# A change to a kernel

A Trainium2 kernel in raw Bass. Each change is traced through the code before it is run; then its result is given, and at the end why.

## The inputs

From the reference program:

~~~python
D_MODEL = 2048
BATCH = 1
SEQ = 256
DEPTH = 1
CHUNK = 64
HEAD_DIM = 64
D_MIX = D_MODEL
A_WIDTH = D_MIX // 4
B_WIDTH = D_MIX // 4
C_WIDTH = D_MIX // 4
D_WIDTH = D_MIX - A_WIDTH - B_WIDTH - C_WIDTH
A_HEADS = A_WIDTH // HEAD_DIM
B_HEADS = B_WIDTH // HEAD_DIM
C_HEADS = C_WIDTH // (2 * HEAD_DIM)
A_DECAY_LORA = 64
A_ICLR_LORA = 64
A_GATE_LORA = 128
B_LEFT_CHUNKS = 8
B_BAND = (B_LEFT_CHUNKS + 1) * CHUNK
REL_CLIP = 128
T5_BUCKETS = 32
T5_MAX_DIST = 128
Q_BLOCK = 128
CONV_WIDTH = 3
N_GROUPS = 4
EXPERTS_PER_GROUP = 8
N_EXPERTS = N_GROUPS * EXPERTS_PER_GROUP
TOP_K_IN_GROUP = 2
EXPERT_HIDDEN = 256
RMS_EPS = 1e-6
RWKV_GN_EPS = 64e-5
SUBLN_EPS = 1e-5
NEG_INF = -1e30
A_COLS = 3 * A_WIDTH + A_DECAY_LORA + A_ICLR_LORA + A_GATE_LORA
B_COLS = 3 * B_WIDTH
C_COLS = 3 * C_WIDTH
D_COLS = 3 * D_WIDTH
IN_COLS = A_COLS + B_COLS + C_COLS + D_COLS
kernel_name = "hybrid_parallel_heads_streaming_encoder"
~~~

The reference program's inputs, by name, type and shape:

~~~text
x: float32 [1, 256, 2048]
w_in: float32 [1, 2048, 6400]
w_out: float32 [1, 2048, 2048]
norm_mix: float32 [1, 2048]
norm_ffn: float32 [1, 2048]
norm_final: float32 [2048]
rwkv_mu: float32 [1, 1792]
rwkv_w0: float32 [1, 512]
rwkv_w2: float32 [1, 64, 512]
rwkv_a0: float32 [1, 512]
rwkv_a2: float32 [1, 64, 512]
rwkv_g2: float32 [1, 128, 512]
rwkv_k_k: float32 [1, 512]
rwkv_k_a: float32 [1, 512]
rwkv_r_k: float32 [1, 8, 64]
rwkv_gn_w: float32 [1, 512]
rwkv_gn_b: float32 [1, 512]
band_rel_bias: float32 [1, 8, 257]
t5_rel_bias: float32 [32, 4]
diff_lambda_q1: float32 [1, 64]
diff_lambda_k1: float32 [1, 64]
diff_lambda_q2: float32 [1, 64]
diff_lambda_k2: float32 [1, 64]
diff_subln_w: float32 [1, 128]
conv_w: float32 [1, 3, 512]
router_group_w: float32 [1, 2048, 4]
router_group_b: float32 [1, 4]
router_expert_w: float32 [1, 2048, 32]
router_expert_b: float32 [1, 32]
expert_w_gate: float32 [1, 32, 2048, 256]
expert_w_up: float32 [1, 32, 2048, 256]
expert_w_down: float32 [1, 32, 256, 2048]
~~~

## The kernel

This version passes the check below. Parts that the changes do not touch are left out, as marked.

~~~python
from contextlib import ExitStack
import math
import numpy as np
import concourse.bass as bass
from concourse import mybir
P = 128
SEQ, DM = 256, 2048
NM = SEQ // P
KT = DM // P
CH = 64
HD = 64
AW = DM // 4
AT = AW // P
A_COLS = 3 * AW + 64 + 64 + 128
IN_COLS = A_COLS + 9 * AW
U = 256
NU_IN = IN_COLS // U
NU_OUT = DM // U
NG_IN = 4 * NU_IN
NG = 4 * (NU_IN + NU_OUT)
NA = A_COLS // U
LEAD, NHI = 3, 4
NGR, NEX, EH = 4, 8, 256
NW = 8
CAP = 64
NPAIR = NEX // 2
ROUNDS = SEQ // CAP
REL = 128
T5B = 32
SPAN = SEQ + P
NEG = -1e30
LAM_INIT = 0.8 - 0.6 * math.exp(-0.3 * 0)
DECAY_C = math.exp(-0.5)
def t5_onehot():
    starts = [(-255, 15), (-90, 14), (-63, 13), (-45, 12), (-31, 11), (-22, 10), (-15, 9), (-11, 8),
              (-7, 7), (-6, 6), (-5, 5), (-4, 4), (-3, 3), (-2, 2), (-1, 1), (0, 0), (1, 17), (2, 18),
              (3, 19), (4, 20), (5, 21), (6, 22), (7, 23), (8, 24), (12, 25), (16, 26), (23, 27),
              (32, 28), (46, 29), (64, 30), (91, 31)]
    t = np.zeros((T5B, SPAN), np.float32)
    for n, (r, b) in enumerate(starts):
        end = starts[n + 1][0] if n + 1 < len(starts) else SPAN - 255
        t[b, r + 255:min(end, SPAN - 255) + 255] = 1.0
    return t
def constants():
    i, j = np.arange(P)[:, None], np.arange(P)[None, :]
    ident = np.eye(P)
# ... lines 47 to 57 left out
    before = i < j
# ... lines 59 to 62 left out
def build(nc, A, out):
    f32, f32r, i32 = mybir.dt.float32, mybir.dt.float32r, mybir.dt.int32
    ALU, ACT, AX = mybir.AluOpType, mybir.ActivationFunctionType, mybir.AxisListType.X
    ctx = ExitStack()
    with ctx:
        def sb(name, shape, dt=f32):
            return ctx.enter_context(nc.sbuf_tensor(name, shape, dt))
        def sem(name):
            return ctx.enter_context(nc.semaphore(name))
        KB = 256
# ... lines 73 to 75 left out
        def at_r(name, kb, *shape):
            return nc.alloc_sbuf_tensor_at(name, [P] + list(shape), f32r, offset=arena_base + int(kb * 1024))
        def at(kb, *shape):
            n = int(np.prod(shape))
            part, (lo, up) = next((a, b) for a, b in zip(arena, parts) if b[0] <= kb < b[1])
            assert kb * KB + n <= up * KB
            v = part[:, int((kb - lo) * KB):int((kb - lo) * KB) + n]
            names = " ".join(f"d{i}" for i in range(len(shape)))
            if len(shape) == 1:
                return v
            return v.rearrange(f"p ({names}) -> p {names}", **{f"d{i}": s for i, s in enumerate(shape) if i})
        ring = at(0, 2, 4, 4 * U)
        ring_r = at_r("ring_r", 0, 2, 4, 4 * U)
        hi = at_r("hi", 32, NHI, 4 * U)
        xTr = at_r("xTr", 48, 2, KT, SEQ)
        yTr = at_r("yTr", 80, 2, 4 * AT, SEQ)
        xs, xn, gain1 = at(112, NM, DM), at(128, NM, DM), at(144, DM)
        relt, relx = at(80, 2 * REL + 1)[0:8, :], at(82, 512)[0:8, :]
        t5h, t5x = at(84, SPAN)[0:T5B, :], at(86, SPAN)[0:4, :]
        lamv = at(88, 4, HD)
        mA = at(112, 14, SEQ)
        r_, k_, v_ = mA[:, 0:4, :], mA[:, 4:8, :], mA[:, 8:12, :]
        decay, chunk_start, Pc = at(126, AT, SEQ), at(130, AT, SEQ), at(134, AT, SEQ)
        Pprev, Pinv = chunk_start, decay
        kk, iclr, kmod = at(138, AT, SEQ), at(142, AT, SEQ), at(146, AT, SEQ)
        bh, kh = iclr, kmod
        AR = at(150, AT, 2, SEQ)
# ... lines 103 to 105 left out
        NK = at(126, 2, 8, 2, 2, CH)
        X, XT = at(100, 2, 8, CH), at(104, 2, 8, CH)
        T1, CT = at(80, 2, 8, CH), at(96, 2, 8, CH)
        H2 = at(96, NM, 8, HD)
        S = [at(84, AT, 2 * HD), at(86, AT, 2 * HD)]
# ... lines 111 to 114 left out
        EX = at(126, 2, 2, 3 * P)
        PT = at(132, 2, 3, P)
# ... lines 117 to 126 left out
        NCONST = 2 * CH + 8 * CH + 3 * P + CAP + NEX
        const = sb("const", [P, NCONST])
        o = 0
        def cut(n):
            nonlocal o
            o += n
            return const[:, o - n:o]
        ident = cut(P)
# ... lines 135 to 138 left out
        headones, before, slot_ix = cut(P), cut(P), cut(CAP)
# ... lines 140 to 157 left out
        st = sb("st", [P, 64])
# ... lines 159 to 178 left out
        bank = [ctx.enter_context(nc.psum_tensor(f"bank{i}", [P, 512], f32)) for i in range(8)]
        K, PJ = bank[:6], bank[6:]
        rel_dram = nc.dram_tensor("rel_scratch", [8, 512], f32)
        t5_dram = nc.dram_tensor("t5_scratch", [4, SPAN], f32)
        x_ld = [sem(f"x_ld{m}") for m in range(NM)]
        gain_ld, par_ld, par2_ld, par3_ld, const_ld = (sem(n) for n in ("gain_ld", "par_ld", "par2_ld", "par3_ld", "const_ld"))
        ring_ld = [[sem(f"ring_ld{s}_{h}") for h in range(2)] for s in range(2)]
        moe_ld = [sem(f"moe_ld{s}") for s in range(NW)]
        x2_ld, gain2_ld, gain3_ld, out_st = sem("x2_ld"), sem("gain2_ld"), sem("gain3_ld"), sem("out_st")
        rel_st, bias_ld = sem("rel_st"), sem("bias_ld")
        dve, act_, pool_ = sem("dve_step"), sem("act_step"), sem("pool_step")
        names = """lam_exp masked hi_done lo_done gran_used pj_evac mix1 mixA
            halves_zero knorm_done prep var_ready rstd_done xs_done xt_ready xhi_done xlo_done
            pool_ones tanhA sgA lora_ps lora_ev kkn_ps g_ev decay_done scan_ready
            prep_done nat_ps nat_ev gram_ps gram_ev n_ev bon_ps bon_ev ct_done t1_ps t1_ev xu_ps xu_ev
            g_ps gs_ev u_ps us_ev s_ps s_ev y_ps ynat_done yt_ps yhi_done ylo_done kr_done relx_done t5_ps t5_ev
            gnw_done sc_ps sm_done ex_done pn_done pt_ps pt_ev o_ps osq_done yc_done oT_ps dconv0 dconv1
            wo_ev x2g_done sq_done hi2_done lo2_done tx_ps txa_ev txb_ev lgm_ps logit_dif exp_done goh_done h_half
            rank_ps total_ps keys_done cw_done coef_half route_done low_used high_used sel_done ga_ps ga_ev coef_ps coef_ev th_done h_done
            hT_ps hT_ev yg_hi yg_lo selT_ps selT_ev sct_ps sct_ev sq3_done go""".split()
        s = {n: sem(n) for n in names}
        class Steps:
            def __init__(self, eng, own):
                self.eng, self.own, self.count = eng, own, {}
            def __call__(self, ins, signal=None):
                g = signal if signal is not None else self.own
                self.count[g] = self.count.get(g, 0) + 1
                ins.then_inc(g, 1)
                self.eng.wait_ge(g, self.count[g])
        ctx.enter_context(nc.allow_non_contiguous_dma(reason="parameter vectors of a few KiB"))
        block = ctx.enter_context(nc.Block())
# ... lines 210 to 212 left out
        NU_GROUP = 3 * NEX
        assert NU_GROUP % NW == 0
        NUQ = 12
        def landed(k):
            return 16 * (k // NW + 1)
        LAND = 16 * NU_GROUP // NW
        CREDIT = NW // 2
        def used_up(k):
            return "low_used" if k % 2 == 0 else "high_used"
        w_in_v = A["w_in"].rearrange("l (p t) n -> p (l t) n", t=KT)
        w_out_v = A["w_out"].rearrange("l (t p) n -> p (l t) n", p=P)
        wg_v, wu_v = (A[n].rearrange("l (g h a s) (p t) n -> (l g) h s a p (t n)", g=NGR, h=2, a=2, s=2, t=KT)
                      for n in ("expert_w_gate", "expert_w_up"))
        wd_v = A["expert_w_down"].rearrange("l (g h a s) (p k) n -> (l g) h s a p (k n)", g=NGR, h=2, a=2, s=2, p=P)
        x_v = A["x"].rearrange("b (m p) d -> (b m) p d", p=P)
        out_v = out.rearrange("b (m p) d -> (b m) p d", p=P)
        def bc(v, n=P):
            return bass.AP(v.tensor, v.offset, [[0, n]] + [list(a) for a in v.ap])
        def cols(v):
            return v.rearrange("l (t p) -> p (l t)", p=P)
        def backwards(t):
            return t.rearrange("p (m t) -> p m t", m=NM)[:, :, ::-1]
        def backwards2(t):
            return t.rearrange("p a (m t) -> p a m t", m=NM)[:, :, :, ::-1]
        YA, YB, YC, YD0, YD1 = 2, 6, 10, 11, 12
        NBH, NCH = 8, 4
        def maps(i):
            return 1 if i < NBH else 2
        def sm_count(i):
            return 3 * sum(maps(n) for n in range(i + 1))
        def pt_bank(i):
            return K[2 + i % 2] if i < NBH else K[4]
        @block.sync
        def _(sp):
            for m in range(NM):
                sp.dma_start(xs[:, m, :], x_v[m]).then_inc(x_ld[m], 16)
            def moe_unit(g, k):
                h, u = k // NUQ, k % NUQ
                dst, ld = wslot[k % NW], moe_ld[k % NW]
                src = (wg_v, wu_v)[u % 4 // 2][g][h][u // 4][u % 2] if u < 8 else wd_v[g][h][(u - 8) // 2][u % 2]
                sp.dma_start(dst, src).then_inc(ld, 16)
            for n in range(NU_IN + NU_OUT):
                for half in range(2):
# ... lines 256 to 261 left out
                    else:
# ... lines 263 to 265 left out
                        src = w_out_v[:, t0:t0 + KT // 4, nb * 2 * U:(nb + 1) * 2 * U]
                    sp.dma_start(dst, src).then_inc(ring_ld[n % 2][half], 16)
                if n == NU_IN + 1:
                    for m in range(NM):
# ... lines 270 to 292 left out
            sp.wait_ge(s["ga_ev"], more * (8 * NGR * (ROUNDS - 1) + 4) + 8 * NGR)
            sp.dma_start(gain3, bc(A["norm_final"])).then_inc(gain3_ld, 16)
            for m in range(NM):
                for half in range(2):
# ... lines 297 to 300 left out
        NPAR = 18
        @block.gpsimd
        def _(pool):
            step = Steps(pool, pool_)
            G = nc.gpsimd
# ... lines 306 to 317 left out
            def rsqrt(t):
                pool.wait_ge(s["var_ready"], step.count.get(s["rstd_done"], 0) + 1)
                half = mhalf[:, 0:1]
                if len(t.shape) == 3:
                    half = half.unsqueeze(2)
                step(G.tensor_tensor(t, t, half.to_broadcast(list(t.shape)), ALU.pow), s["rstd_done"])
            step(G.memset(mhalf[:, :], -0.5))
            step(G.memset(zeros[:, :].bitcast(f32), 0.0), s["pool_ones"])
            step(G.memset(ones[:, :], 1.0), s["pool_ones"])
            early = len(loads) // 4
            for dst, src in loads[:early]:
                pool.dma_start(dst, src).then_inc(par_ld, 16)
            rsqrt(st[:, 0:1])
            for dst, src in loads[early:2 * early]:
                pool.dma_start(dst, src).then_inc(par_ld, 16)
            rsqrt(st[:, 1:2])
            for dst, src in loads[2 * early:]:
                pool.dma_start(dst, src).then_inc(par_ld, 16)
            pool.dma_start(rb[:, 0:NGR], bc(A["router_group_b"][0])).then_inc(par2_ld, 16)
            pool.dma_start(rb[:, NGR:36], bc(A["router_expert_b"][0])).then_inc(par2_ld, 16)
            pool.wait_ge(s["relx_done"], 3)
            pool.dma_start(rel_dram[:, :], relx[:, :]).then_inc(rel_st, 16)
            pool.wait_ge(s["t5_ev"], 1)
            pool.dma_start(t5_dram[:, :], t5x[:, :]).then_inc(rel_st, 16)
            pool.wait_ge(rel_st, 32)
            for m in range(NM):
                w = P * (m + 1)
                pool.dma_start(biasB[:, :, P * m:P * m + w],
                               bass.AP(rel_dram, P - P * m, [[1, P], [512, 8], [1, w]])).then_inc(bias_ld, 16)
                pool.dma_start(biasC[:, :, P * m:P * m + w],
                               bass.AP(t5_dram, P - P * m, [[1, P], [SPAN, 4], [1, w]])).then_inc(bias_ld, 16)
            pool.wait_ge(s["lora_ps"], 1)
            pool.dma_start(gnw[:, :], bc(A["rwkv_gn_w"][0])).then_inc(par3_ld, 16)
            pool.dma_start(gnb[:, :], bc(A["rwkv_gn_b"][0])).then_inc(par3_ld, 16)
            pool.wait_ge(s["gram_ev"], 8)
            for i in range(10):
                if i >= 2:
                    pool.wait_ge(s["t1_ps"], i - 1)
                step(G.tensor_tensor(CT[:, i % 2], NK[:, i % 2, :, 0, 0, :],
                                     m_levt[:, i // 2 + 1:i // 2 + 2, :].to_broadcast([P, 8, CH]), ALU.mult), s["ct_done"])
            pool.wait_ge(par3_ld, 32)
            pool.wait_ge(s["bon_ev"], 1)
            pool.wait_ge(s["nat_ev"], 6)
            pool.wait_ge(s["g_ev"], 2)
            pool.wait_ge(s["t1_ps"], 10)
            for m in range(NM):
                step(G.tensor_tensor(H2[:, m], nat[:, 2, m, :].rearrange("p (h v) -> p h v", h=8),
# ... lines 365 to 371 left out
            for i in range(NCH):
                rsqrt(cst[:, :, 1:2])
            pool.wait_ge(s["pj_evac"], 3 + 19 - NA)
            b_, c_, h_ = (Dq[:, 0, i] for i in range(3))
            step(G.memset(Du[:, :, 0:2], 0.0))
# ... lines 377 to 382 left out
            step(G.tensor_tensor(c_, c_, b_, ALU.mult), s["dconv0"])
            pool.wait_ge(s["ylo_done"], YC)
            pool.dma_start(gain2, bc(A["norm_ffn"][0])).then_inc(gain2_ld, 16)
            pool.dma_start(rw[:, :, 0:NGR], A["router_group_w"].rearrange("l (t p) g -> p (l t) g", t=KT)).then_inc(par2_ld, 16)
            pool.dma_start(rw[:, :, NGR:36], A["router_expert_w"].rearrange("l (t p) g -> p (l t) g", t=KT)).then_inc(par2_ld, 16)
            rsqrt(st[:, 0:NM])
            for m in range(NM):
                rsqrt(st[:, m:m + 1])
        @block.scalar
        def _(act):
            step = Steps(act, act_)
            A_ = nc.scalar.activation
            def copy(dst, src, signal=None, **kw):
                step(A_(dst, src, ACT.Copy, **kw), signal)
            act.dma_start(gain1, bc(A["norm_mix"][0])).then_inc(gain_ld, 16)
            act.dma_start(const[:, :], A["const"]).then_inc(const_ld, 16)
            for b in range(8):
                act.wait_ge(s["xt_ready"], b + 1)
                A_(xTr[:, 0, 2 * b:2 * b + 2, :], K[b % 6][:, :].rearrange("p (t n) -> p t n", t=2),
                   ACT.Copy).then_inc(s["xhi_done"], 1)
            B_dst = [backwards2(qB[:, 0:2]), backwards2(qB[:, 2:4]), kB[:, 0:2], kB[:, 2:4],
                     vB[:, :, 0:U], vB[:, :, U:2 * U]]
            C_dst = [backwards2(qC[:, 0:2]), backwards2(qC[:, 2:4]), kC[:, 0:2], kC[:, 2:4],
                     vC[:, :, 0:U], vC[:, :, U:2 * U]]
            D_dst = [Dq[:, i // 3, i % 3] for i in range(6)]
            def evac(n):
                act.wait_ge(s["gran_used"], 4 * n + 4)
                i = (n - NA) % 6
                src = PJ[n % 2][:, :]
# ... lines 412 to 425 left out
            pos = {"split": 0, "pe": 0}
            def split_hi():
                g = pos["split"]
                if g == NG:
                    return
                pos["split"] += 1
                n, q = divmod(g, 4)
                act.wait_ge(ring_ld[n % 2][q // 2], 16 * (n // 2 + 1))
                if g >= NHI:
                    act.wait_ge(s["gran_used"], g - NHI + 1)
                A_(hi[:, g % NHI, :], ring[:, n % 2, q, :], ACT.Copy).then_inc(s["hi_done"], 1)
            def advance(k):
                for _ in range(k):
                    split_hi()
                    pos["pe"] += 1
                    n = (pos["pe"] - 1) // 4 - 1
                    if pos["pe"] % 4 == 1 and NA <= n < NU_IN:
                        evac(n)
            def keep(n):
                act.wait_ge(s["gran_used"], 4 * n + 4)
                if n == 0:
                    act.wait_ge(s["prep"], 1)
                for h in range(2):
                    i = 2 * order[n] + h
                    A_(mA[:, i, :], PJ[n % 2][:, h * SEQ:(h + 1) * SEQ], ACT.Copy,
                       scale=omu[:, i:i + 1]).then_inc(s["mix1"], 1)
            for _ in range(LEAD):
                split_hi()
            advance(4)
            keep(0)
            act.wait_ge(s["mixA"], 2)
            step(A_(mA[0:64, 12, :], mA[0:64, 12, :], ACT.Tanh), s["tanhA"])
            step(A_(mA[:, 13, :], mA[:, 13, :], ACT.Tanh, scale=0.5), s["tanhA"])
            advance(4)
            keep(1)
            act.wait_ge(s["t5_ps"], 1)
            copy(t5x[:, :], K[5][0:4, 0:SPAN], s["t5_ev"])
            advance(4)
            keep(2)
            act.wait_ge(s["lora_ps"], 1)
            act.wait_ge(s["prep"], 7)
            for c in range(AT):
                step(A_(decay[:, c, :], K[c // 2][:, (c % 2) * SEQ:(c % 2 + 1) * SEQ], ACT.Tanh,
# ... lines 469 to 514 left out
            def exps(i):
                act.wait_ge(s["sm_done"], sm_count(i))
                for j in range(maps(i)):
                    for m in range(NM):
                        lo, up = P * m, P * m + P * (m + 1)
                        E = EX[:, i % 2, j, lo:up]
                        step(A_(E, E, ACT.Exp, bias=nmx[:, i % 2, j, m:m + 1], accum_out=rsum[:, i % 2, j, m:m + 1]),
                             s["ex_done"])
            def probs_copy(i):
                act.wait_ge(s["pt_ps"], i + 1)
                if i >= 2:
                    act.wait_ge(s["o_ps"], i - 1)
                copy(PT[:, i % 2], pt_bank(i)[:, 0:3 * P].rearrange("p (a b) -> p a b", a=3), s["pt_ev"])
            def out_high(p):
                act.wait_ge(s["o_ps"], 2 * p + 2)
                copy(backwards(yTr[:, 0, 4 + p, :]), K[4 + p % 2][:, 0:SEQ].rearrange("p (m t) -> p m t", m=NM),
                     s["yhi_done"])
            def squares(i):
                act.wait_ge(s["o_ps"], NBH + i + 1)
                if i >= 1:
                    act.wait_ge(s["yc_done"], i)
                for m in range(NM):
                    step(A_(sq_junk, K[5][:, m * P:(m + 1) * P], ACT.Square, accum_out=cst[:, m, 0:1]), s["osq_done"])
            def out_high_c(i):
                act.wait_ge(s["oT_ps"], i + 1)
                copy(backwards(yTr[:, 0, 8 + i, :]), K[5][:, SEQ:2 * SEQ].rearrange("p (m t) -> p m t", m=NM),
                     s["yhi_done"])
# ... lines 542 to 566 left out
            def square_block(nb):
                for m in range(NM):
                    act.wait_ge(s["wo_ev"], 2 * nb + m + 1)
                    cells = slice(32 * nb, 32 * nb + 32)
                    step(A_(hi2[:, m, :, cells], x2[:, m, nb * 512:(nb + 1) * 512].rearrange("p (t q) -> p t q", t=KT),
                            ACT.Square, accum_out=ssq[:, m, nb:nb + 1]), s["sq_done"])
            def rows_high(nb):
                for m in range(NM):
                    act.wait_ge(s["x2g_done"], 2 * nb + m + 1)
                    copy(hi2[:, m, :, 32 * nb:32 * nb + 32], x2g[:, m, :].rearrange("p (q t) -> p t q", t=KT), s["hi2_done"])
            def logit_rows(nb):
                act.wait_ge(s["tx_ps"], nb + 1)
                if nb >= 1:
                    act.wait_ge(s["lgm_ps"], nb)
                copy(xTn[0], PJ[0][:, :].rearrange("p (j n) -> p j n", j=2), s["txa_ev"])
# ... lines 582 to 596 left out
            def selT_copy(q, par):
                act.wait_ge(s["selT_ps"], q + 1)
                A_(SelT[:, par], bank[1][:, 0:2 * P].rearrange("p (m n) -> p m n", m=2),
                   ACT.Copy).then_inc(s["selT_ev"], 1)
            def xg_copy(q, b, bk):
                act.wait_ge(s["ga_ps"], q * 4 + (b + 1))
                A_(xg[:, 4 * b:4 * b + 4, :], bk[:, :].rearrange("p (t n) -> p t n", t=4),
                   ACT.Copy).then_inc(s["ga_ev"], 1)
            def y_high(q, n, dst):
                A_(dst, bank[4 + n][:, :], ACT.Copy).then_inc(s["yg_hi"], 1)
            def quad(q, i, h, first=False, last=False):
                def tanh(st_):
                    for n in ("low_used", "high_used"):
                        act.wait_ge(s[n], i * (NU_GROUP // 2) + (CREDIT + NUQ // 2 * h + 2 * st_ + 2))
                    act.wait_ge(s["coef_ev"], q + 1)
                    A_(th[:, st_, :], bank[2 + st_][:, 0:EH], ACT.Tanh, scale=coef[:, h, 2:3]).then_inc(s["th_done"], 1)
                def hT_copy(st_):
                    act.wait_ge(s["hT_ps"], q * 2 + (st_ + 1))
                    A_(hT[:, st_], bank[0][:, 0:2 * P].rearrange("p (a b) -> p a b", a=2),
                       ACT.Copy).then_inc(s["hT_ev"], 1)
                if not first:
                    for n in (2, 3):
# ... lines 619 to 657 left out
                    step(A_(sq_dump, x2[:, m, n * 512:(n + 1) * 512], ACT.Square, accum_out=ssq[:, m, n:n + 1]), s["sq3_done"])
        @block.tensor
        def _(pe):
            MM = nc.tensor.matmul
            def T(dst, src):
                return nc.tensor.transpose(dst, src, ident)
            pe.sem_inc(s["low_used"], CREDIT)
            pe.sem_inc(s["high_used"], CREDIT)
            pe.wait_ge(const_ld, 16)
            for b in range(8):
                if b >= 6:
                    pe.wait_ge(s["xlo_done"], b - 5)
                for m in range(NM):
                    if b == 0:
                        pe.wait_ge(s["xs_done"], m + 1)
                    for t in (2 * b, 2 * b + 1):
                        ins = T(K[b % 6][:, (t % 2) * SEQ + m * P:(t % 2) * SEQ + (m + 1) * P], xn[:, m, t * P:(t + 1) * P])
                ins.then_inc(s["xt_ready"], 1)
            pos = {"g": 0}
            def clear(b_):
                MM(b_[:, :], zeros[:, :], xTr[:, 0, 0:2, :], start=True, stop=False)
            def clear_half(b_, n):
                MM(b_, zeros[:, 0:CH].bitcast(f32), nat[:, 2, 0, 0:n], start=True, stop=False)
            pe.wait_ge(s["pool_ones"], 2)
            def in_granule(n, q):
                if n == 0:
                    pe.wait_ge(s["xlo_done"], 2 * q + 2)
                elif q == 0 and n >= 2:
                    if n - 2 < NA:
                        pe.wait_ge(s["mixA"], 2 * (n - 1))
                    else:
                        pe.wait_ge(s["pj_evac"], n - 1 - NA)
                if q == 0:
                    clear(PJ[n % 2])
                g = 4 * n + q
                wh = hi[:, g % NHI, :].rearrange("p (t c) -> p t c", t=4)
                wl = ring_r[:, n % 2, q, :].rearrange("p (t c) -> p t c", t=4)
                for h in range(2):
                    half = slice(h * P, (h + 1) * P)
                    for tt in range(4):
                        t = 4 * q + tt
                        if order[n] in natural:
                            pairs = [(xTr[:, a, t, half], w[:, tt, :]) for a, w in ((0, wh), (1, wh), (0, wl))]
                        else:
                            pairs = [(w[:, tt, half], xTr[:, a, t, :]) for w, a in ((wh, 0), (wh, 1), (wl, 0))]
                        for k, (a, b) in enumerate(pairs):
                            ins = MM(PJ[n % 2][:, h * U:(h + 1) * U], a, b, start=False,
                                     stop=h == 1 and q == 3 and tt == 3 and k == 2)
                return ins
# ... lines 707 to 723 left out
            def granules(k):
                for _ in range(k):
                    g = pos["g"]
                    pos["g"] += 1
                    n, q = divmod(g, 4)
                    pe.wait_ge(s["lo_done"], g + 1)
                    ins = in_granule(n, q) if n < NU_IN else out_granule(n, q)
                    ins.then_inc(s["gran_used"], 1)
            granules(8)
            pe.wait_ge(par_ld, 16 * NPAR)
            pe.wait_ge(s["xlo_done"], 8)
            MM(K[5][0:4, 0:SPAN], t5t[:, :], t5h, start=True, stop=True).then_inc(s["t5_ps"], 1)
            granules(4)
            pe.wait_ge(s["t5_ev"], 1)
            pe.wait_ge(s["tanhA"], 2)
            for c in range(AT):
                MM(K[c // 2][:, (c % 2) * SEQ:(c % 2 + 1) * SEQ], lora[0:64, c * P:(c + 1) * P], mA[0:64, 12, :],
                   start=True, stop=True)
                MM(K[2 + c // 2][:, (c % 2) * SEQ:(c % 2 + 1) * SEQ], lora[64:128, c * P:(c + 1) * P],
                   mA[64:128, 12, :], start=True, stop=True)
# ... lines 744 to 760 left out
            ins.then_inc(s["bon_ps"], 1)
            pe.wait_ge(s["knorm_done"], 2)
            for i, src in enumerate((bh, kh, v_)):
                if i == 2:
# ... lines 765 to 770 left out
            def place(h):
                return h % 2, slice(HD * (h % 2), HD * (h % 2) + HD), h // 2
            def chunk(a):
                return slice(CH * a, CH * a + CH)
# ... lines 775 to 846 left out
            pe.wait_ge(s["xu_ev"], 18)
            pe.wait_ge(s["halves_zero"], 2)
            for c in range(4):
                m, rows = c // 2, chunk(c % 2)
                tok = slice(c * CH, c * CH + CH)
                S_ = S[(c - 1) % 2]
# ... lines 853 to 913 left out
            def transpose_probs(i):
                pe.wait_ge(s["pn_done"], i + 1)
                if i == NBH:
                    pe.wait_ge(s["ylo_done"], YB - 1)
                elif i > NBH:
                    pe.wait_ge(s["pt_ev"], i)
                elif i >= 2:
                    pe.wait_ge(s["pt_ev"], i - 1)
                for k in range(3):
                    ins = T(pt_bank(i)[:, k * P:(k + 1) * P], EX[:, i % 2, 0, k * P:(k + 1) * P])
                ins.then_inc(s["pt_ps"], 1)
            def values(i):
                pe.wait_ge(s["pt_ev"], i + 1)
                pt = PT[:, i % 2]
                if i < NBH:
# ... lines 929 to 934 left out
                    MM(o_[:, P:2 * P], v_[:, 0, :], pt[:, 1, :], start=True, stop=False)
                    MM(o_[:, P:2 * P], v_[:, 1, :], pt[:, 2, :], start=False, stop=True).then_inc(s["o_ps"], 1)
                else:
                    h = i - NBH
# ... lines 939 to 943 left out
            def transpose_out(i):
                pe.wait_ge(s["yc_done"], i + 1)
                for m in range(NM):
                    ins = T(K[5][:, SEQ + m * P:SEQ + (m + 1) * P], yc[:, m, :])
                ins.then_inc(s["oT_ps"], 1)
# ... lines 949 to 968 left out
            def rows_transpose(nb):
                if nb == 0:
                    pe.wait_ge(s["pj_evac"], NU_IN - NA)
                else:
                    pe.wait_ge(s["txa_ev"], nb)
                    pe.wait_ge(s["txb_ev"], nb)
                for m in range(NM):
                    pe.wait_ge(s["x2g_done"], 2 * nb + m + 1)
                    for j in range(4):
                        ins = T(PJ[j // 2][:, (j % 2) * SEQ + m * P:(j % 2) * SEQ + (m + 1) * P], x2g[:, m, j * P:(j + 1) * P])
                ins.then_inc(s["tx_ps"], 1)
            def logits(nb):
                if nb == 0:
                    pe.wait_ge(par2_ld, 16 * 4)
                pe.wait_ge(s["txa_ev"], nb + 1)
                for j in range(4):
                    if j == 2:
                        pe.wait_ge(s["txb_ev"], nb + 1)
                    for m in range(NM):
                        ins = MM(K[4 + m][:, 0:36], xTn[j // 2][:, j % 2, m * P:(m + 1) * P], rw[:, 4 * nb + j, :],
                                 start=nb == 0 and j == 0, stop=nb == 3 and j == 3)
                ins.then_inc(s["lgm_ps"], 1)
# ... lines 991 to 1000 left out
            R = bank[1]
            MM(R[:, 0:NP16], before, pm[:, 0, :], start=True, stop=True)
            MM(R[:, NP16:2 * NP16], ones[:, :], pm[:, 0, :], start=True, stop=False)
            MM(R[:, NP16:2 * NP16], before, pm[:, 1, :], start=False, stop=True).then_inc(s["rank_ps"], 1)
            MM(bank[5][:, 0:NP16], ones[:, :], pm[:, 0, :], start=True, stop=False)
            MM(bank[5][:, 0:NP16], ones[:, :], pm[:, 1, :], start=False, stop=True).then_inc(s["total_ps"], 1)
            def sel_transpose(q):
                pe.wait_ge(s["sel_done"], q + 1)
                for m in range(NM):
                    ins = T(bank[1][:, m * P:(m + 1) * P], Sel[:, m, :].bitcast(f32))
                ins.then_inc(s["selT_ps"], 1)
            def coefs(hq):
                for a in range(2):
                    for m in range(NM):
                        ins = MM(bank[0][CAP * a:CAP * a + CAP, 0:3], Sel[:, m, CAP * a:CAP * a + CAP].bitcast(f32),
                                 cwr[:, m, 2 * hq + a, :], start=m == 0, stop=m == NM - 1)
                    ins.then_inc(s["coef_ps"], 1)
            def gather(b, bk):
                for k in range(4):
                    t = 4 * b + k
                    for m in range(NM):
                        MM(bk[:, k * P:(k + 1) * P], hi2[:, m, t, :], Sel[:, m, :], start=m == 0, stop=False)
                        ins = MM(bk[:, k * P:(k + 1) * P], lo2[:, m, t, :], Sel[:, m, :], start=False, stop=m == NM - 1)
                ins.then_inc(s["ga_ps"], 1)
            def scatter(par, m, bk, src):
                MM(bk[:, :], SelT[:, par, m, :], src[:, 0, :], start=True, stop=False)
                MM(bk[:, :], SelT[:, par, m, :], src[:, 1, :], start=False, stop=True).then_inc(s["sct_ps"], 1)
            def quad(q, i, h, first=False, last=False):
                nxt = (h + 1) % 2
                def gate_up(st_, c):
                    b = NUQ * h + 4 * st_ + c // 2 * 2
                    if c % 2 == 0:
                        for k in (b, b + 1):
                            pe.wait_ge(moe_ld[k % NW], i * LAND + landed(k))
                    for t in range(8 * (c % 2), 8 * (c % 2) + 8):
                        for a, used in enumerate(("low_used", "high_used")):
                            ins = MM(bank[2 + st_][CAP * a:CAP * a + CAP, c // 2 * U:(c // 2 + 1) * U],
                                     xg[:, t, CAP * a:CAP * a + CAP], wslot[(b + a) % NW][:, t * U:(t + 1) * U],
                                     start=t == 0, stop=t == KT - 1)
                            if t == KT - 1:
                                ins.then_inc(s[used], 1)
                def hidden(st_):
                    pe.wait_ge(s["h_done"], q * 2 + (st_ + 1))
                    for k in range(2):
                        ins = T(bank[0][:, k * P:(k + 1) * P], hb[:, st_, k::2])
                    ins.then_inc(s["hT_ps"], 1)
                def down(st_, k):
                    b = NUQ * h + 8 + 2 * st_
                    if k == 0:
                        for kk_ in (b, b + 1):
                            pe.wait_ge(moe_ld[kk_ % NW], i * LAND + landed(kk_))
                    for n in range(4):
                        for a, used in enumerate(("low_used", "high_used")):
                            ins = MM(bank[4 + n][CAP * a:CAP * a + CAP, :], hT[:, st_, k, CAP * a:CAP * a + CAP],
                                     wslot[(b + a) % NW][:, k * DM + n * 512:k * DM + (n + 1) * 512],
                                     start=st_ == 0 and k == 0, stop=st_ == 1 and k == 1)
                            if n == 3 and k == 1:
                                ins.then_inc(s[used], 1)
                def scatters(n):
                    if first:
                        return
                    pe.wait_ge(s["yg_lo"], q * 4 + (n - 3))
                    if n == 0:
                        pe.wait_ge(s["selT_ev"], q + 1)
                        pe.wait_ge(s["hT_ev"], q * 2)
                    for m in range(NM):
                        if n:
                            pe.wait_ge(s["sct_ev"], q * 8 + (2 * n + m - 9))
                        scatter(nxt, m, bank[m], yg[:, n % 2])
# ... lines 1070 to 1147 left out
            for m in range(NM):
                for n in range(4):
                    pe.wait_ge(s["yg_lo"], p_ * 4 + (n + 1 if m == 0 else 4))
                    scatter(1, m, bank[4 * m + n], yg[:, n] if n < 2 else yg2[:, n - 2])
        @block.vector
        def _(v):
            step = Steps(v, dve)
            V = nc.vector
            TT, TS, STT = V.tensor_tensor, V.tensor_scalar, V.scalar_tensor_tensor
            def norm(src, dst, gain, m, signal=None, permuted=False):
                step(V.tensor_tensor_reduce(dst, src, src, 1.0, 0.0, ALU.mult, ALU.add, st[:, m:m + 1]))
                step(TS(st[:, m:m + 1], st[:, m:m + 1], 1.0 / DM, 1e-6, ALU.mult, ALU.add), s["var_ready"])
                v.wait_ge(s["rstd_done"], step.count[s["var_ready"]])
                if permuted:
                    dst = dst.rearrange("p (t q) -> p t q", t=KT)
                    src, gain = (a.rearrange("p (q t) -> p t q", t=KT) for a in (src, gain))
                step(STT(dst, src, st[:, m:m + 1], gain, ALU.mult, ALU.mult), signal)
            for m in range(NM):
                v.wait_ge(x_ld[m], 16)
                if m == 0:
                    v.wait_ge(gain_ld, 16)
                norm(xs[:, m, :], xn[:, m, :], gain1, m, s["xs_done"], permuted=True)
            for b in range(8):
                v.wait_ge(s["xhi_done"], b + 1)
                TT(xTr[:, 1, 2 * b:2 * b + 2, :], K[b % 6][:, :].rearrange("p (t n) -> p t n", t=2),
                   xTr[:, 0, 2 * b:2 * b + 2, :].bitcast(f32), ALU.subtract).then_inc(s["xlo_done"], 1)
            pos = {"split": 0}
            def split_lo(k):
                for _ in range(k):
                    g = pos["split"]
                    pos["split"] += 1
                    n, q = divmod(g, 4)
                    v.wait_ge(s["hi_done"], g + 1)
                    TT(ring_r[:, n % 2, q, :], ring[:, n % 2, q, :], hi[:, g % NHI, :].bitcast(f32),
                       ALU.subtract).then_inc(s["lo_done"], 1)
            def mix(n):
                for h in range(2):
                    i = 2 * order[n] + h
                    v.wait_ge(s["mix1"], 2 * n + 2)
                    step(STT(mA[:, i, 1:], PJ[n % 2][:, h * SEQ:(h + 1) * SEQ - 1], mu[:, i:i + 1], mA[:, i, 1:],
                             ALU.mult, ALU.add), s["mixA"])
            split_lo(LEAD)
            v.wait_ge(par_ld, 16 * NPAR)
            step(TS(omu[:, :], mu[:, :], -1.0, 1.0, ALU.mult, ALU.add), s["prep"])
            step(TS(w0h[:, :], w0h[:, :], 0.5, None, ALU.mult), s["prep"])
            step(TS(a0h[:, :], a0h[:, :], 0.5, None, ALU.mult), s["prep"])
            step(TS(ok_a[:, :], k_a[:, :], -1.0, 1.0, ALU.mult, ALU.add), s["prep"])
            split_lo(1)
            for i in range(2):
                step(V.tensor_tensor_reduce(lamv[:, 2 * i, :], lamv[:, 2 * i, :], lamv[:, 2 * i + 1, :], 1.0, 0.0,
                                            ALU.mult, ALU.add, lam[:, i:i + 1]), s["prep"])
            step(TS(subw[:, :], subw[:, :], 1.0 - LAM_INIT, None, ALU.mult), s["prep"])
            split_lo(3)
            mix(0)
            v.wait_ge(s["tanhA"], 2)
            step(TS(mA[:, 13, :], mA[:, 13, :], 0.5, 0.5, ALU.mult, ALU.add), s["sgA"])
            split_lo(2)
# ... lines 1205 to 1231 left out
            split_lo(1)
            v.wait_ge(s["knorm_done"], 2)
            step(TS(kmod, kmod, 1e-12, None, ALU.max))
            split_lo(1)
# ... lines 1236 to 1274 left out
            def over8(t):
                return t.unsqueeze(1).to_broadcast([P, 8, CH])
# ... lines 1277 to 1301 left out
            def heads(t):
                return t.rearrange("p (h v) -> p h v", h=8)
            a8, b8 = st[:, 16:24], st[:, 24:32]
            def centre(m):
                y = heads(K[2 + m][:, :])
                v.wait_ge(s["y_ps"], 2 * m + 2)
                step(V.tensor_reduce(a8, y, AX, ALU.add))
                step(TS(a8, a8, 1.0 / HD, None, ALU.mult))
                step(TT(Yn[:, m], y, a8.unsqueeze(2).to_broadcast([P, 8, HD]), ALU.subtract))
            def variance(m):
                step(TT(ysq, Yn[:, m], Yn[:, m], ALU.mult))
                step(V.tensor_reduce(b8, ysq, AX, ALU.add))
                step(TS(b8, b8, 1.0 / HD, 64e-5, ALU.mult, ALU.add), s["var_ready"])
            def scale_gate(m):
                v.wait_ge(s["rstd_done"], NM + m + 1)
                step(TT(Yn[:, m], Yn[:, m], b8.unsqueeze(2).to_broadcast([P, 8, HD]), ALU.mult))
                v.wait_ge(s["gnw_done"], m + 1)
                step(TT(Yn[:, m], Yn[:, m], Gt[:, m], ALU.mult))
                step(TT(Yn[:, m], Yn[:, m], H2[:, m], ALU.add), s["ynat_done"])
# ... lines 1321 to 1382 left out
            def out_low(p):
                v.wait_ge(s["yhi_done"], 2 + p + 1)
                step(TT(backwards(yTr[:, 1, 4 + p, :]), K[4 + p % 2][:, 0:SEQ].rearrange("p (m t) -> p m t", m=NM),
                        backwards(yTr[:, 0, 4 + p, :].bitcast(f32)), ALU.subtract), s["ylo_done"])
            def head_norm(i):
                v.wait_ge(s["osq_done"], 2 * (i + 1))
                step(TS(cst[:, :, 1:2], cst[:, :, 0:1], 1.0 / P, 1e-5, ALU.mult, ALU.add), s["var_ready"])
                v.wait_ge(s["rstd_done"], 2 * NM + i + 1)
                if i >= 1:
                    v.wait_ge(s["oT_ps"], i)
                for m in range(NM):
                    step(STT(yc[:, m, :], K[5][:, m * P:(m + 1) * P], cst[:, m, 1:2], subw[:, :], ALU.mult,
                             ALU.mult), s["yc_done"] if m == 1 else None)
            def out_low_c(i):
                v.wait_ge(s["yhi_done"], YB + i + 1)
                step(TT(backwards(yTr[:, 1, 8 + i, :]), K[5][:, SEQ:2 * SEQ].rearrange("p (m t) -> p m t", m=NM),
                        backwards(yTr[:, 0, 8 + i, :].bitcast(f32)), ALU.subtract), s["ylo_done"])
# ... lines 1400 to 1439 left out
            def residual(nb):
                v.wait_ge(s["gran_used"], NG_IN + 8 * (nb + 1))
                for m in range(NM):
                    t = x2[:, m, nb * 512:(nb + 1) * 512]
                    step(TT(t, t, K[2 * (nb % 2) + m][:, :], ALU.add), s["wo_ev"])
                    step(TT(x2g[:, m, :], t, gain2[:, nb * 512:(nb + 1) * 512], ALU.mult), s["x2g_done"])
            def logit_rows(nb):
                v.wait_ge(s["tx_ps"], nb + 1)
                if nb >= 1:
                    v.wait_ge(s["lgm_ps"], nb)
                step(V.tensor_copy(xTn[1], PJ[1][:, :].rearrange("p (j n) -> p j n", j=2)), s["txb_ev"])
            def rows_low(nb):
                cells = slice(32 * nb, 32 * nb + 32)
                for m in range(NM):
                    v.wait_ge(s["hi2_done"], 2 * nb + m + 1)
                    step(TT(lo2[:, m, :, cells], x2g[:, m, :].rearrange("p (q t) -> p t q", t=KT),
                            hi2[:, m, :, cells].bitcast(f32), ALU.subtract), s["lo2_done"])
# ... lines 1457 to 1478 left out
            def b4(t, n):
                return t.to_broadcast([P, NM, n])
            def r(i):
                return rt[:, :, i:i + 1]
            def first_max(dst, val, best, n):
                step(TT(eq[:, :, 0:n], val, b4(best, n), ALU.is_equal))
                step(TT(eq[:, :, 0:n], eq[:, :, 0:n], down8[:, NEX - n:NEX].unsqueeze(1).to_broadcast([P, NM, n]),
                        ALU.mult))
                step(V.tensor_reduce(r(15), eq[:, :, 0:n], AX, ALU.max))
                step(TT(dst, eq[:, :, 0:n], b4(r(15), n), ALU.is_equal))
# ... lines 1489 to 1512 left out
            def select(col):
                cols_ = slice(col, col + 2) if isinstance(col, int) else bass.ds(col, 2)
                TT(Sel[:, :, :].rearrange("p m (a c) -> p m a c", a=2),
                   slot_ix[:, 0:CAP].unsqueeze(1).unsqueeze(1).to_broadcast([P, NM, 2, CAP]),
                   keys[:, :, cols_].unsqueeze(3).to_broadcast([P, NM, 2, CAP]),
                   ALU.is_equal).then_inc(s["sel_done"], 1)
# ... lines 1519 to 1538 left out
            def coef_copy(q, par):
                v.wait_ge(s["coef_ps"], q * 2 + 2)
                TS(coef[:, par, :], bank[0][:, 0:3], 0.5, None, ALU.mult).then_inc(s["coef_half"], 1)
                v.wait_ge(s["coef_half"], q + 1)
                STT(coef[:, par, 0:2], coef[:, par, 0:2], coef[:, par, 2:3], coef[:, par, 2:3].to_broadcast([P, 2]), ALU.mult,
                    ALU.mult).then_inc(s["coef_ev"], 1)
            def add_scattered(n, m, bk, count):
                v.wait_ge(s["sct_ps"], count)
                t = x2[:, m, n * 512:(n + 1) * 512]
                TT(t, t, bk[:, :], ALU.add).then_inc(s["sct_ev"], 1)
            def y_low(q, n, buf):
                v.wait_ge(s["yg_hi"], q * 4 + (n + 1))
                TT(buf[:, 1, :], bank[4 + n][:, :], buf[:, 0, :].bitcast(f32), ALU.subtract).then_inc(s["yg_lo"], 1)
            def quad(q, i, h, first=False, last=False):
                def gating(st_):
                    v.wait_ge(s["th_done"], q * 2 + (st_ + 1))
                    b = bank[2 + st_]
                    STT(hb[:, st_, :], th[:, st_, :], 1.0, b[:, 0:EH], ALU.add, ALU.mult).then_inc(s["h_half"], 1)
                    v.wait_ge(s["h_half"], q * 2 + (st_ + 1))
                    STT(hb[:, st_, :], hb[:, st_, :], coef[:, h, st_:st_ + 1], b[:, EH:2 * EH], ALU.mult,
                        ALU.mult).then_inc(s["h_done"], 1)
                def adds(n):
                    if not first:
                        for m in range(NM):
                            add_scattered(n, m, bank[m], q * 8 + (2 * n + m - 7))
# ... lines 1564 to 1608 left out
INPUTS = ["x", "w_in", "w_out", "norm_mix", "norm_ffn", "norm_final", "rwkv_mu", "rwkv_w0", "rwkv_w2", "rwkv_a0",
# ... lines 1610 to 1613 left out
def kernel(**inputs):
# ... lines 1615 to 1617 left out
    arrays, A = {}, {}
# ... lines 1619 to 1621 left out
    for name, a in given.items():
        arrays[f"in_{name}"] = a
        A[name] = nc.dram_tensor(f"in_{name}", a.shape, mybir.dt.from_np(a.dtype), kind="ExternalInput").ap()
    out = nc.dram_tensor("out", (1, SEQ, DM), mybir.dt.float32, kind="ExternalOutput").ap()
# ... lines 1626 to 1629 left out
~~~

## The check

Each version is built for the chip and then run in the instruction-level simulator with its race detector on. The run must end, and the outputs must be finite and agree with the reference within bounds. A version can fail by a data race, a semaphore race, a deadlock, NaN or inf, wrong values, a read of memory that it has not written, or a refusal by the build. The simulator fills memory that was never written with NaN and refuses most reads of bytes that still belong to an earlier tile.

## Change 1, to the kernel above

~~~diff
--- before.py
+++ after.py
@@ -89,7 +89,7 @@
         hi = at_r("hi", 32, NHI, 4 * U)
         xTr = at_r("xTr", 48, 2, KT, SEQ)
         yTr = at_r("yTr", 80, 2, 4 * AT, SEQ)
-        xs, xn, gain1 = at(112, NM, DM), at(128, NM, DM), at(144, DM)
+        xs, xsq, gain1, diag = at(112, NM, DM), at(128, NM, DM), at(144, KT), at(144.25, NM, P)
         relt, relx = at(80, 2 * REL + 1)[0:8, :], at(82, 512)[0:8, :]
         t5h, t5x = at(84, SPAN)[0:T5B, :], at(86, SPAN)[0:4, :]
         lamv = at(88, 4, HD)
@@ -188,7 +188,7 @@
         rel_st, bias_ld = sem("rel_st"), sem("bias_ld")
         dve, act_, pool_ = sem("dve_step"), sem("act_step"), sem("pool_step")
         names = """lam_exp masked hi_done lo_done gran_used pj_evac mix1 mixA
-            halves_zero knorm_done prep var_ready rstd_done xs_done xt_ready xhi_done xlo_done
+            sq1_done diag_done halves_zero knorm_done prep var_ready rstd_done xs_done xt_ready xhi_done xlo_done
             pool_ones tanhA sgA lora_ps lora_ev kkn_ps g_ev decay_done scan_ready
             prep_done nat_ps nat_ev gram_ps gram_ev n_ev bon_ps bon_ev ct_done t1_ps t1_ev xu_ps xu_ev
             g_ps gs_ev u_ps us_ev s_ps s_ev y_ps ynat_done yt_ps yhi_done ylo_done kr_done relx_done t5_ps t5_ev
@@ -219,7 +219,7 @@
         CREDIT = NW // 2
         def used_up(k):
             return "low_used" if k % 2 == 0 else "high_used"
-        w_in_v = A["w_in"].rearrange("l (p t) n -> p (l t) n", t=KT)
+        w_in_v = A["w_in"].rearrange("l (t p) n -> p (l t) n", p=P)
         w_out_v = A["w_out"].rearrange("l (t p) n -> p (l t) n", p=P)
         wg_v, wu_v = (A[n].rearrange("l (g h a s) (p t) n -> (l g) h s a p (t n)", g=NGR, h=2, a=2, s=2, t=KT)
                       for n in ("expert_w_gate", "expert_w_up"))
@@ -328,10 +328,8 @@
             for dst, src in loads[:early]:
                 pool.dma_start(dst, src).then_inc(par_ld, 16)
             rsqrt(st[:, 0:1])
-            for dst, src in loads[early:2 * early]:
-                pool.dma_start(dst, src).then_inc(par_ld, 16)
             rsqrt(st[:, 1:2])
-            for dst, src in loads[2 * early:]:
+            for dst, src in loads[early:]:
                 pool.dma_start(dst, src).then_inc(par_ld, 16)
             pool.dma_start(rb[:, 0:NGR], bc(A["router_group_b"][0])).then_inc(par2_ld, 16)
             pool.dma_start(rb[:, NGR:36], bc(A["router_expert_b"][0])).then_inc(par2_ld, 16)
@@ -394,12 +392,18 @@
             A_ = nc.scalar.activation
             def copy(dst, src, signal=None, **kw):
                 step(A_(dst, src, ACT.Copy, **kw), signal)
-            act.dma_start(gain1, bc(A["norm_mix"][0])).then_inc(gain_ld, 16)
             act.dma_start(const[:, :], A["const"]).then_inc(const_ld, 16)
-            for b in range(8):
+            act.dma_start(gain1, cols(A["norm_mix"])).then_inc(gain_ld, 16)
+            act.wait_ge(x_ld[0], 16)
+            step(A_(xsq[:, 0, :], xs[:, 0, :], ACT.Square, accum_out=st[:, 0:1]), s["sq1_done"])
+            def x_high(b):
+                if b == 0:
+                    act.wait_ge(gain_ld, 16)
                 act.wait_ge(s["xt_ready"], b + 1)
-                A_(xTr[:, 0, 2 * b:2 * b + 2, :], K[b % 6][:, :].rearrange("p (t n) -> p t n", t=2),
-                   ACT.Copy).then_inc(s["xhi_done"], 1)
+                for j in range(2):
+                    t = 2 * b + j
+                    A_(xTr[:, 0, t, :], K[b % 6][:, j * SEQ:(j + 1) * SEQ], ACT.Copy,
+                       scale=gain1[:, t:t + 1]).then_inc(s["xhi_done"], 1)
             B_dst = [backwards2(qB[:, 0:2]), backwards2(qB[:, 2:4]), kB[:, 0:2], kB[:, 2:4],
                      vB[:, :, 0:U], vB[:, :, U:2 * U]]
             C_dst = [backwards2(qC[:, 0:2]), backwards2(qC[:, 2:4]), kC[:, 0:2], kC[:, 2:4],
@@ -449,8 +453,10 @@
                     i = 2 * order[n] + h
                     A_(mA[:, i, :], PJ[n % 2][:, h * SEQ:(h + 1) * SEQ], ACT.Copy,
                        scale=omu[:, i:i + 1]).then_inc(s["mix1"], 1)
-            for _ in range(LEAD):
-                split_hi()
+            for b in range(8):
+                if b % 2 == 0 and b < 2 * LEAD:
+                    split_hi()
+                x_high(b)
             advance(4)
             keep(0)
             act.wait_ge(s["mixA"], 2)
@@ -664,15 +670,20 @@
             pe.sem_inc(s["low_used"], CREDIT)
             pe.sem_inc(s["high_used"], CREDIT)
             pe.wait_ge(const_ld, 16)
+            def x_transpose(b, m):
+                for t in (2 * b, 2 * b + 1):
+                    ins = MM(K[b % 6][:, (t % 2) * SEQ + m * P:(t % 2) * SEQ + (m + 1) * P], xs[:, m, t * P:(t + 1) * P],
+                             diag[:, m, :], start=True, stop=True)
+                return ins
+            pe.wait_ge(s["diag_done"], 1)
+            for b in range(6):
+                x_transpose(b, 0)
+            pe.wait_ge(s["diag_done"], 2)
             for b in range(8):
                 if b >= 6:
-                    pe.wait_ge(s["xlo_done"], b - 5)
-                for m in range(NM):
-                    if b == 0:
-                        pe.wait_ge(s["xs_done"], m + 1)
-                    for t in (2 * b, 2 * b + 1):
-                        ins = T(K[b % 6][:, (t % 2) * SEQ + m * P:(t % 2) * SEQ + (m + 1) * P], xn[:, m, t * P:(t + 1) * P])
-                ins.then_inc(s["xt_ready"], 1)
+                    pe.wait_ge(s["xlo_done"], 2 * (b - 5))
+                    x_transpose(b, 0)
+                x_transpose(b, 1).then_inc(s["xt_ready"], 1)
             pos = {"g": 0}
             def clear(b_):
                 MM(b_[:, :], zeros[:, :], xTr[:, 0, 0:2, :], start=True, stop=False)
@@ -681,7 +692,7 @@
             pe.wait_ge(s["pool_ones"], 2)
             def in_granule(n, q):
                 if n == 0:
-                    pe.wait_ge(s["xlo_done"], 2 * q + 2)
+                    pe.wait_ge(s["xlo_done"], 4 * q + 4)
                 elif q == 0 and n >= 2:
                     if n - 2 < NA:
                         pe.wait_ge(s["mixA"], 2 * (n - 1))
@@ -731,7 +742,7 @@
                     ins.then_inc(s["gran_used"], 1)
             granules(8)
             pe.wait_ge(par_ld, 16 * NPAR)
-            pe.wait_ge(s["xlo_done"], 8)
+            pe.wait_ge(s["xlo_done"], 16)
             MM(K[5][0:4, 0:SPAN], t5t[:, :], t5h, start=True, stop=True).then_inc(s["t5_ps"], 1)
             granules(4)
             pe.wait_ge(s["t5_ev"], 1)
@@ -1154,23 +1165,23 @@
             step = Steps(v, dve)
             V = nc.vector
             TT, TS, STT = V.tensor_tensor, V.tensor_scalar, V.scalar_tensor_tensor
-            def norm(src, dst, gain, m, signal=None, permuted=False):
-                step(V.tensor_tensor_reduce(dst, src, src, 1.0, 0.0, ALU.mult, ALU.add, st[:, m:m + 1]))
+            v.wait_ge(x_ld[1], 16)
+            step(V.tensor_tensor_reduce(xsq[:, 1, :], xs[:, 1, :], xs[:, 1, :], 1.0, 0.0, ALU.mult, ALU.add, st[:, 1:2]))
+            v.wait_ge(s["sq1_done"], 1)
+            for m in range(NM):
                 step(TS(st[:, m:m + 1], st[:, m:m + 1], 1.0 / DM, 1e-6, ALU.mult, ALU.add), s["var_ready"])
-                v.wait_ge(s["rstd_done"], step.count[s["var_ready"]])
-                if permuted:
-                    dst = dst.rearrange("p (t q) -> p t q", t=KT)
-                    src, gain = (a.rearrange("p (q t) -> p t q", t=KT) for a in (src, gain))
-                step(STT(dst, src, st[:, m:m + 1], gain, ALU.mult, ALU.mult), signal)
-            for m in range(NM):
-                v.wait_ge(x_ld[m], 16)
-                if m == 0:
+            v.wait_ge(const_ld, 16)
+            for m in range(NM):
+                v.wait_ge(s["rstd_done"], m + 1)
+                step(TS(diag[:, m, :], ident, st[:, m:m + 1], None, ALU.mult), s["diag_done"])
+            def x_low(b):
+                if b == 0:
                     v.wait_ge(gain_ld, 16)
-                norm(xs[:, m, :], xn[:, m, :], gain1, m, s["xs_done"], permuted=True)
-            for b in range(8):
-                v.wait_ge(s["xhi_done"], b + 1)
-                TT(xTr[:, 1, 2 * b:2 * b + 2, :], K[b % 6][:, :].rearrange("p (t n) -> p t n", t=2),
-                   xTr[:, 0, 2 * b:2 * b + 2, :].bitcast(f32), ALU.subtract).then_inc(s["xlo_done"], 1)
+                for j in range(2):
+                    t = 2 * b + j
+                    v.wait_ge(s["xhi_done"], t + 1)
+                    STT(xTr[:, 1, t, :], K[b % 6][:, j * SEQ:(j + 1) * SEQ], gain1[:, t:t + 1],
+                        xTr[:, 0, t, :].bitcast(f32), ALU.mult, ALU.subtract).then_inc(s["xlo_done"], 1)
             pos = {"split": 0}
             def split_lo(k):
                 for _ in range(k):
@@ -1186,13 +1197,16 @@
                     v.wait_ge(s["mix1"], 2 * n + 2)
                     step(STT(mA[:, i, 1:], PJ[n % 2][:, h * SEQ:(h + 1) * SEQ - 1], mu[:, i:i + 1], mA[:, i, 1:],
                              ALU.mult, ALU.add), s["mixA"])
-            split_lo(LEAD)
+            for b in range(8):
+                if b % 2 == 0 and b < 2 * LEAD:
+                    split_lo(1)
+                x_low(b)
+            split_lo(1)
             v.wait_ge(par_ld, 16 * NPAR)
             step(TS(omu[:, :], mu[:, :], -1.0, 1.0, ALU.mult, ALU.add), s["prep"])
             step(TS(w0h[:, :], w0h[:, :], 0.5, None, ALU.mult), s["prep"])
             step(TS(a0h[:, :], a0h[:, :], 0.5, None, ALU.mult), s["prep"])
             step(TS(ok_a[:, :], k_a[:, :], -1.0, 1.0, ALU.mult, ALU.add), s["prep"])
-            split_lo(1)
             for i in range(2):
                 step(V.tensor_tensor_reduce(lamv[:, 2 * i, :], lamv[:, 2 * i, :], lamv[:, 2 * i + 1, :], 1.0, 0.0,
                                             ALU.mult, ALU.add, lam[:, i:i + 1]), s["prep"])
~~~

### Trace

1. The diff, hunk by hunk.
- Arena: `xn` becomes `xsq` at 128, `gain1` shrinks to [P,16] at 144, and `diag` [P,2,128] sits at 144.25.
- Semaphores: `sq1_done` and `diag_done` are new.
- `w_in_v`: rows go from `(p t)` to `(t p)`.
- Pool: the second part of `loads` moves after the second `rsqrt`.
- ACT: const load, gain load, Square of `xs[:,0]`, then `x_high` with two scaled copies per bank.
- ACT order: the first three `split_hi` calls interleave with `x_high`.
- PE: transposes become matmuls of `xs` with `diag` into K[0..5]; the `xlo_done` counts double (2(b-5), 4q+4, 16).
- DVE: `norm` goes; a square, two `var_ready` steps, two `diag` steps and `x_low` arrive; four early `split_lo` calls are placed around it.

2. Arena bytes. `gain1` takes 64 bytes at 144 KiB. `diag` starts 64 floats, or 256 bytes, later and ends at 145.25. They are disjoint. `iclr` covers 142 to 146, but the printed `lora_ps` stage is behind PE's wait for `xlo_done` 16, after all `gain1` and `diag` reads. `xsq` covers 128 to 144. Its two writers finish before `diag_done`, so the later `decay` and `kk` users follow them.

3. Layout. `xs[:, m, t*P:(t+1)*P]` puts feature d = 128t + p on output partition p. `cols` gives `gain1[p,t]` = gain of 128t + p, and the new `w_in_v` gives row 128t + p. For d = 130, all three give t = 1, p = 2. The matmul computes xs.T @ diag, so cell (d, n) is xs[n,d] times rstd[n]. That matches the old normalised row, permuted consistently.

4. Who writes `st` before it is read? ACT writes `st[:,0:1]` after `x_ld[0]` and signals `sq1_done` 1. DVE writes `st[:,1:2]` after `x_ld[1]` and steps on it. DVE waits for `sq1_done` 1, then raises `var_ready` to 1 and 2. Pool's first `rsqrt` waits for 1 and touches column 0; the second waits for 2 and touches column 1. DVE waits for `rstd_done` 1, then 2, before building each `diag` half, and `const_ld` covers `ident`. Later fixed counts such as `NM + m + 1` still start from two, so the chain holds.

5. PE start. `diag_done` 1 follows both `sq1_done` and DVE's own `x_ld[1]` wait, so both `xs` rows have landed. Six m=0 passes fill K[0..5] columns 0:128 and 256:384. After `diag_done` 2 the m=1 passes fill the rest. Does a later `start=True` damage the earlier columns? The Trainium skill's PSUM page says it clears bits, not data, and each cell here is a single matmul, so the earlier values remain.

6. Bank reuse. b=6 waits for `xlo_done` 2, meaning t=0 and t=1 of K[0] are read by DVE, and each followed its `xhi_done`. b=7 waits for 4, releasing K[1]. Granule q=0 waits for 4, covering t=0..3; q=3 waits for 16. The t5 matmul into K[5] waits for 16. These counts agree with two increments per bank.

7. Is there a cycle? ACT: split 0, `x_high` 0 and 1, split 1, `x_high` 2 and 3, split 2, `x_high` 4 to 7, then `advance`. DVE: `split_lo` before b=0, 2 and 4, then one more after b=7, needing `hi_done` 4. ACT issues split 3 first in `advance(4)`, with g=3 < NHI, so no `gran_used` wait. Split 4 needs `gran_used` 1, available after `lo_done` 1 and `xlo_done` 4. `keep(0)` needs `prep` 1, which DVE reaches after `par_ld`. Pool needs only `var_ready` 2 to issue the remaining loads; their total stays the same. There is no cycle here.

8. Operand legality. ACT Copy with a [P,1] scale already has the form seen in `keep`. DVE's `STT` has one PSUM tensor, one SBUF tensor and an SBUF pointer scalar, all starting at partition 0. That is within the one-PSUM-input rule. Both matmul operands are f32 in SBUF, as in `coefs`.

9. Next, ACT and DVE on one bank. ACT runs, for b=0, j=0: copy of `K[0][:, 0:256]`, `xhi_done` 1; then at once j=1: copy of `K[0][:, 256:512]`, `xhi_done` 2. DVE runs `v.wait_ge(s["xhi_done"], t + 1)`. With t=0 it is released at 1 and reads `K[0][:, 0:256]`. Is anything holding ACT's j=1 back until DVE has finished? ACT has no wait between the two j trips, and DVE needs only count 1. So ACT reads columns 256:512 and DVE reads 0:256 of the same 2 KiB bank in all four quadrants, unordered.

10. Could this be harmless because both are reads of disjoint columns? The Trainium skill's PSUM page says no: ScalarE read against VectorE read on one bank × quadrant raises `PSUM_COLLISION`, disjoint columns included, and readers mostly get wrong data. Before the change one ACT copy took the whole bank, DVE waited for it, and ACT went on to another bank. The kernel's `mix` waits for `mix1` 2n+2, so both halves leave PJ before DVE touches it; `x_low` has no equivalent.

11. A middle and last trip. For b=3, DVE is released at 7 for K[3] columns 0:256 while ACT may be on 256:512, t=7. For b=7, bank K[1], count 15 releases DVE while ACT may still copy t=15. DVE's t=2b+1 read needs ACT to have finished the bank, so only the first half of each bank is exposed: eight openings.

12. Weighing. Layout, counts, arena overlap, the `st` chain and queue order close. The exposed fault is step 9: ACT and DVE in the same K bank with no order, first possible at b=0. Whether the detector counts two reads as a conflict is the remaining doubt; no byte is written and read without order there. The forecast is a PSUM bank conflict on K[0] between `x_high` and `x_low`.

Verdict before the run: it fails with a data race (chance of passing: 37 in 100).

### Result

The version failed with a data race.

~~~text
PsumBankConflict: PSUM bank conflict (core 0): DVE READ(bank0) and the earlier Activation READ(bank0) both use PSUM bank 0, partitions 0-31, and nothing orders them: the earlier instruction is Activation instruction #6 and engine DVE is only synchronized with Activation instructions through #5.
Prior Instruction I-711 : ACT Activation out=[dt.float32r@xTr_51_set+256:[[8192, 128], [1, 256]]] in=[dt.float32@bank0_set+256:[[512, 128], [1, 256]], 0, dt.float32@arena112_set+8193:[[20480, 128], [1, 1]], 0] func=ActivationFunctionType.Copy  update:S[xhi_done]++1
Current Instruction I-9344 : DVE TensorScalarPtr wait:S[xhi_done]>=1 out=[dt.float32r@xTr_51_set+4096:[[8192, 128], [1, 256]]] in=[dt.float32@bank0_set:[[512, 128], [1, 256]], dt.float32@arena112_set+8192:[[20480, 128], [1, 1]], dt.float32@xTr_51_set:[[8192, 128], [1, 256]]] op0=AluOpType.mult reverse0=False op1=AluOpType.subtract reverse1=False apply_transpose=False is_tensor_scalar_addr=False is_scalar_tensor_tensor=True is_tensor_tensor_scan=False negate_second_output=False  update:S[xlo_done]++1
~~~

## Trying a fix

Step 9 found it. The Activation READ is `x_high(0)`, j=1: `bank0_set+256` into `xTr_51_set+256`. The DVE READ is `x_low(0)`, j=0: `bank0_set`, released by `xhi_done]>=1`. A repair can hold DVE until both copies finish, count 2b+2, as `mix` does with `mix1`.

~~~diff
--- before.py
+++ after.py
@@ -1180,5 +1180,5 @@
                 for j in range(2):
                     t = 2 * b + j
-                    v.wait_ge(s["xhi_done"], t + 1)
+                    v.wait_ge(s["xhi_done"], 2 * b + 2)
                     STT(xTr[:, 1, t, :], K[b % 6][:, j * SEQ:(j + 1) * SEQ], gain1[:, t:t + 1],
                         xTr[:, 0, t, :].bitcast(f32), ALU.mult, ALU.subtract).then_inc(s["xlo_done"], 1)
~~~

Count 2b+2 comes from the second copy of bank b, so DVE enters each K bank only after ACT has left it. PE refills K[0] and K[1] after `xlo_done` 2 and 4, so it also follows ACT. `x_high` waits for nothing that the held DVE trip supplies within its bank, so no cycle appears; the last count, 16, is reached. What remains is a second fault in values or in a left-out arena user that the early stop hid. Chance of passing: 89 in 100.

The patched version passed the check.

The run confirms that the one moved count passes the whole check, with the rest of change 1 kept; the patched version was not run on a chip. The patch cures the fault: both ACT copies of a bank now come before either DVE read of it. Holding DVE is one repair and not the only one: ACT's second copy could instead wait for DVE's first read, which would order the same pair. It gives up the overlap of ACT's second copy with DVE's first read in the same bank, which was the conflict itself. No other printed place needs the same mend.

## Why change 1 failed

The Trainium skill's PSUM page gives the rule: two different engines may not access one bank × quadrant at once, reads against reads and disjoint columns included. It measured ScalarE against VectorE reads as `PSUM_COLLISION`, with mostly wrong reader data. Before the change, one copy took the whole bank and carried the single `xhi_done` increment that DVE waited for. On a chip the fault shows when the two reads overlap in time; the failing version was not run on one.

The trace in hindsight. The forecast was right. Step 9 decided it, and the message prints that same pair. Step 10 supplied the rule and the contrast with the old single copy. Step 11's other openings follow from the same lines, but the run stopped at the first. The doubt in step 12, whether the detector counts two reads as a conflict, is settled: it does. The patched version changes only that wait, so its pass bears on steps 2 to 8 with their lines as traced: no second fault showed in the layout, the arena, the `st` chain, the bank reuse or the queue order.

To carry over. When one whole-bank PSUM copy is split into several on one engine, check that each of them is ordered against every access that a second engine makes to the same bank and 32-partition quadrant, even if both only read and the columns are disjoint. Waiting for the last of the copies, as here, is one way.
